# A change to a kernel

A Trainium2 kernel in raw Bass for eight cores. Each change is traced through the code before it is run; then its result is given, and at the end why.

## The inputs

From the reference program:

~~~python
D_MODEL = 2048
BATCH = 4
SEQ = 4096
DEPTH = 1
MLA_HEADS = 8
QK_NOPE_DIM = 128
QK_ROPE_DIM = 64
V_HEAD_DIM = 128
Q_LORA_RANK = 512
KV_LORA_RANK = 256
ROPE_THETA = 10000.0
Q_BLOCK = 128
DIL_PATTERNS = ((128, 1), (512, 4), (2048, 16))
DIL_GROUPS = 3
DIL_HEADS_PER_GROUP = 4
DIL_HEADS = DIL_GROUPS * DIL_HEADS_PER_GROUP
DIL_HEAD_DIM = 128
DIL_BLOCK = 128
ALIBI_MAX_BIAS = 8.0
D_FF = 5504
CONV_WIDTH = 3
NORM_EPS = 1e-6
MLA_Q_DIM = MLA_HEADS * (QK_NOPE_DIM + QK_ROPE_DIM)
MLA_KV_DIM = MLA_HEADS * (QK_NOPE_DIM + V_HEAD_DIM)
DIL_QKV_DIM = DIL_HEADS * DIL_HEAD_DIM
DIL_OUT_DIM = DIL_HEADS_PER_GROUP * DIL_HEAD_DIM
IN_SPLITS = (Q_LORA_RANK, KV_LORA_RANK, QK_ROPE_DIM, DIL_QKV_DIM, DIL_QKV_DIM, DIL_QKV_DIM, D_MODEL, D_MODEL)
D_IN = Q_LORA_RANK + KV_LORA_RANK + QK_ROPE_DIM + 3 * DIL_QKV_DIM + 2 * D_MODEL
kernel_name = 'hybrid_mla_dilated_convffn'
def setup_inputs(seed: int = 0) -> dict:
    key = jax.random.key(seed)
    ks = jax.random.split(key, 17)
    def w(k, shape, fan_in):
        return jax.random.normal(k, shape, jnp.float32) * (fan_in ** -0.5)
    def gain(k, shape):
        return 1.0 + 0.02 * jax.random.normal(k, shape, jnp.float32)
    return {
        'x': jax.random.normal(ks[0], (BATCH, SEQ, D_MODEL), jnp.float32),
        'attn_norm_g': gain(ks[1], (DEPTH, D_MODEL)),
        'w_in': w(ks[2], (DEPTH, D_MODEL, D_IN), D_MODEL),
        'b_gate': 0.02 * jax.random.normal(ks[3], (DEPTH, 2 * D_MODEL), jnp.float32),
        'q_norm_g': gain(ks[4], (DEPTH, Q_LORA_RANK)),
        'w_uq': w(ks[5], (DEPTH, Q_LORA_RANK, MLA_Q_DIM), Q_LORA_RANK),
        'kv_norm_g': gain(ks[6], (DEPTH, KV_LORA_RANK)),
        'w_ukv': w(ks[7], (DEPTH, KV_LORA_RANK, MLA_KV_DIM), KV_LORA_RANK),
        'w_o_mla': w(ks[8], (DEPTH, MLA_HEADS * V_HEAD_DIM, D_MODEL), MLA_HEADS * V_HEAD_DIM),
        'w_o_dil': w(ks[9], (DEPTH, DIL_OUT_DIM, D_MODEL), DIL_OUT_DIM),
        'w_out': w(ks[10], (DEPTH, D_MODEL, D_MODEL), D_MODEL),
        'ffn_norm_g': gain(ks[11], (DEPTH, D_MODEL)),
        'w_up': w(ks[12], (DEPTH, D_MODEL, 2 * D_FF), D_MODEL),
        'conv_w': w(ks[13], (DEPTH, CONV_WIDTH, 2 * D_FF), CONV_WIDTH),
        'conv_b': 0.02 * jax.random.normal(ks[14], (DEPTH, 2 * D_FF), jnp.float32),
        'w_down': w(ks[15], (DEPTH, D_FF, D_MODEL), D_FF),
        'final_norm_g': gain(ks[16], (D_MODEL,)),
    }
~~~

## The kernel

This version passes the check below. Parts that the changes do not touch are left out, as marked.

~~~python
import numpy as np
from contextlib import ExitStack
import concourse.bass as bass
import concourse.mybir as mybir
from concourse.bass_utils import run_bass_kernel_spmd
F32, BF16 = mybir.dt.float32, mybir.dt.bfloat16
AF = mybir.ActivationFunctionType
ALU = mybir.AluOpType
D = 2048
SEQ = 4096
NOWN = 2048
HALO0 = 2046
NEXT = NOWN + 2
D_FF = 5504
EPS = 1e-6
NEG = -30000.0
SC_MLA = 192.0 ** -0.5
SC_DIL = 128.0 ** -0.5
DILS = (1, 4, 16)
V_ATTN_G, V_FFN_G, V_FIN_G, V_Q_G, V_KV_G, V_BGATE, V_CONVB, V_CONVW, V_CTX, V_EPS, V_TINY, NVEC = \
    0, 16, 32, 48, 52, 54, 86, 172, 430, 431, 432, 433
DBG = {}
class T:
    __slots__ = ("name", "t", "lw", "rd")
    def __init__(self, name, t):
        self.name, self.t, self.lw, self.rd = name, t, None, []
class View:
    def __init__(self, parent, ap):
        self.p, self.t = parent, ap
    lw = property(lambda s: s.p.lw, lambda s, v: setattr(s.p, "lw", v))
    rd = property(lambda s: s.p.rd, lambda s, v: setattr(s.p, "rd", v))
class Op:
    __slots__ = ("eng", "fn", "reads", "writes", "dma", "key", "deps", "need_inc", "sem", "val",
                 "idx", "phase", "xdeps", "par")
    def __init__(self, eng, fn, reads, writes, dma, key, xdeps=None):
        self.eng, self.fn, self.reads, self.writes, self.dma, self.key = eng, fn, reads, writes, dma, key
        self.deps, self.need_inc, self.sem, self.val, self.xdeps = [], False, None, 0, xdeps or []
        self.par = False
class Prog:
    ENGS = ("pe", "act", "dve", "pool", "sp")
    def __init__(self, nc, es):
        self.nc, self.es = nc, es
        self.eobj = {"pe": nc.tensor, "act": nc.scalar, "dve": nc.vector, "pool": nc.gpsimd, "sp": nc.sync}
        self.esem = {e: es.enter_context(nc.semaphore("sem_" + e)) for e in self.ENGS}
        self.ecnt = {e: 0 for e in self.ENGS}
        self.ksem, self.kcnt = {}, {}
        self.waited = {e: {} for e in self.ENGS}
        self.ops, self.nops, self.phase = [], 0, 0
        self.last = {e: None for e in self.ENGS}
        self.pending_dma = []
        self.stores = []
        self.stats = {e: 0 for e in self.ENGS}
    def op(self, eng, fn, reads=(), writes=(), dma=False, key=None, xdeps=None):
        o = Op(eng, fn, list(reads), list(writes), dma, key, xdeps)
        o.idx, o.phase = self.nops, self.phase
        self.nops += 1
        self.ops.append(o)
        return o
    def dma(self, eng, out_ap, in_ap, reads=(), writes=(), key=None, par=False, **kw):
        assert key is not None
        o = self.op(eng, lambda E: E.dma_start(out=out_ap, in_=in_ap, **kw), reads, writes, True, key)
        o.par = par
        return o
    def _sem_for_key(self, key):
        if key not in self.ksem:
            self.ksem[key] = self.es.enter_context(self.nc.semaphore("k_" + key))
            self.kcnt[key] = 0
        return self.ksem[key]
    def end_phase(self):
# ... lines 70 to 115 left out
        for o in ops + bars:
            E = self.eobj[o.eng]
# ... lines 118 to 145 left out
class Ring:
    def __init__(self, tiles):
        self.tiles, self.i = tiles, 0
    def next(self):
        t = self.tiles[self.i % len(self.tiles)]
        self.i += 1
        return t
def build_program(stop_after=99, dbg=False):
    nc = bass.Bass("TRN2", target_bir_lowering=False)
    es = ExitStack()
    P = Prog(nc, es)
    def dram(name, shape, dt, kind):
        return nc.dram_tensor(name, list(shape), dt, kind=kind).ap()
    xT = dram("xT", [16, 128, 16, 256], F32, "ExternalInput")
    vecs_d = dram("vecs", [128, NVEC], F32, "ExternalInput")
    cos_d = dram("cosT", [64, SEQ], F32, "ExternalInput")
    sin_d = dram("sinT", [64, SEQ], F32, "ExternalInput")
    tri_d = dram("tri", [128, 128], F32, "ExternalInput")
    bm_d = dram("biasmat", [128, 12 * 2 * 128], F32, "ExternalInput")
    ident_d = dram("ident", [128, 128], F32, "ExternalInput")
    w_lat_d = dram("w_lat", [7, 128, 16 * 128], F32, "ExternalInput")
    w_dil_d = dram("w_dil", [36, 128, 16 * 128], F32, "ExternalInput")
    w_gate_d = dram("w_gate", [32, 128, 16 * 128], F32, "ExternalInput")
    w_uq_d = dram("w_uq", [16, 128, 4 * 128], F32, "ExternalInput")
    w_ukv_d = dram("w_ukv", [16, 128, 2 * 128], F32, "ExternalInput")
    w_omla_d = dram("w_omla", [16, 128, 8 * 128], F32, "ExternalInput")
    w_odil_d = dram("w_odil", [16, 128, 4 * 128], F32, "ExternalInput")
    w_out_d = dram("w_out", [16, 128, 16 * 128], F32, "ExternalInput")
    w_up_d = dram("w_up", [86, 128, 16 * 128], F32, "ExternalInput")
    w_dn0_d = dram("w_dn0", [16, 128, 22 * 128], F32, "ExternalInput")
    w_dn1_d = dram("w_dn1", [16, 128, 21 * 128], F32, "ExternalInput")
    outT = dram("outT", [4, 128, 16, 512], F32, "ExternalOutput")
    Hs = dram("Hs", [16, 128, 16, 256], BF16, "Internal")
    MOs = dram("MOs", [12, 128, NEXT], BF16, "Internal")
    Hs_T = T("Hs", None)
    MOs_T = T("MOs", None)
    def sb(ctx, name, shape, dt):
        return T(name, ctx.enter_context(nc.sbuf_tensor(name, list(shape), dt)))
    banks = [T("bank%d" % i, es.enter_context(nc.psum_tensor("bank%d" % i, [128, 512], F32))) for i in range(7)]
    tbank_t = es.enter_context(nc.psum_tensor("tbank", [128, 1024], BF16))
    tbank = T("tbank", tbank_t)
    tps = Ring([View(tbank, tbank_t[:, i * 128:(i + 1) * 128]) for i in range(8)])
    vecs = sb(es, "vecs_sb", [128, NVEC], F32)
    ones = sb(es, "ones_sb", [128, 128], BF16)
    tri = sb(es, "tri_sb", [128, 128], BF16)
    ident = sb(es, "ident_sb", [128, 128], BF16)
    P.dma("sp", vecs.t[:], vecs_d, writes=[vecs], key="c_vecs")
    P.dma("pool", tri.t[:], tri_d, writes=[tri], key="c_tri")
    P.dma("pool", ident.t[:], ident_d, writes=[ident], key="c_ident")
    P.op("dve", lambda E: E.memset(ones.t[:], 1.0), writes=[ones])
    ones32 = sb(es, "ones32_sb", [128, 128], F32)
    P.op("dve", lambda E: E.memset(ones32.t[:], 1.0), writes=[ones32])
    def dump(name, tile, shape2):
        d = dram("dbg_" + name, shape2, F32, "ExternalOutput")
        src = tile.t[:]
        if len(src.shape) == 3:
            d = d.rearrange("p (a b) -> p a b", a=src.shape[1])
        elif len(src.shape) == 4:
            d = d.rearrange("p (a b c) -> p a b c", a=src.shape[1], b=src.shape[2])
        P.dma("pool", d, src, reads=[tile], key="dbg_" + name)
    def sl(start, count, step):
        return slice(start, start + (count - 1) * step + 1, step)
    def vcol(c, n=128):
        return vecs.t[0:n, c:c + 1]
    def mm(out_T, out_ap, lhsT_ap, rhs_ap, start, stop, reads):
        P.op("pe", lambda E: E.matmul(out_ap, lhsT=lhsT_ap, rhs=rhs_ap, start=start, stop=stop),
             reads=reads, writes=[out_T])
    def act(out_T, out_ap, in_ap, func, reads, bias=None, scale=None):
        kw = {}
        if bias is not None:
            kw["bias"] = bias
        if scale is not None:
            kw["scale"] = scale
        P.op("act", lambda E: E.activation(out=out_ap, in_=in_ap, func=func, **kw), reads=reads, writes=[out_T])
    def tt(out_T, out_ap, in0, in1, op, reads, eng="dve"):
        P.op(eng, lambda E: E.tensor_tensor(out=out_ap, in0=in0, in1=in1, op=op), reads=reads, writes=[out_T])
    def stt(out_T, out_ap, in0, scalar, in1, op0, op1, reads):
        P.op("dve", lambda E: E.scalar_tensor_tensor(out=out_ap, in0=in0, scalar=scalar, in1=in1, op0=op0, op1=op1),
             reads=reads, writes=[out_T])
    def ts(out_T, out_ap, in0, s1, s2, op0, op1, reads):
        if s2 is None:
            P.op("dve", lambda E: E.tensor_scalar(out=out_ap, in0=in0, scalar1=s1, scalar2=None, op0=op0),
                 reads=reads, writes=[out_T])
        else:
            P.op("dve", lambda E: E.tensor_scalar(out=out_ap, in0=in0, scalar1=s1, scalar2=s2, op0=op0, op1=op1),
                 reads=reads, writes=[out_T])
    def recip(out_T, ap, reads):
        P.op("dve", lambda E: E.reciprocal(out=ap, in_=ap), reads=reads, writes=[out_T])
    def rstd_from_ss(ss_T, n, rs_T, inv_dim):
        act(rs_T, rs_T.t[:, 0:n], ss_T.t[:, 0:n], AF.Ln, [ss_T, vecs], bias=vcol(V_EPS), scale=inv_dim)
        act(rs_T, rs_T.t[:, 0:n], rs_T.t[:, 0:n], AF.Exp, [rs_T], scale=-0.5)
    TW = 256
    lat = ExitStack()
    cqn = sb(lat, "cqn", [128, 4, NEXT], BF16)
    ckvn = sb(lat, "ckvn", [128, 2, SEQ], BF16)
    kpe = sb(lat, "kpe", [64, SEQ], BF16)
    with ExitStack() as ph:
        wl = [sb(ph, "wl%d" % i, [128, 16, 128], BF16) for i in range(7)]
        for i in range(7):
            P.dma("pool", wl[i].t[:], w_lat_d[i].rearrange("p (k m) -> p k m", m=128), writes=[wl[i]], key="wl%d" % i)
        xr = Ring([sb(ph, "x1_%d" % i, [128, 16, TW], F32) for i in range(3)])
        sqr = Ring([sb(ph, "sq1_%d" % i, [128, 16, TW], BF16) for i in range(2)])
        hr = Ring([sb(ph, "h1_%d" % i, [128, 16, TW], BF16) for i in range(4)])
        rsr = Ring([sb(ph, "rs1_%d" % i, [128, TW], F32) for i in range(5)])
        raw = Ring([sb(ph, "raw1_%d" % i, [128, 4, TW], F32) for i in range(2)])
        sqs = Ring([sb(ph, "sqs1_%d" % i, [128, 4, TW], BF16) for i in range(2)])
        csr = Ring([sb(ph, "cs1_%d" % i, [64, 2, TW], F32) for i in range(4)])
        tmr = Ring([sb(ph, "tm1_%d" % i, [64, 2, TW], F32) for i in range(2)])
        pb = Ring(banks[0:5])
        ssb = Ring(banks[5:7])
        def stage_n(j):
            t0 = j * TW
            jt, jo = t0 // 512, t0 % 512
            xt = xr.next()
            P.dma("sp", xt.t[:], xT[j], writes=[xt], key="x1_%d" % (j % 3))
            cs = csr.next()
            P.dma("sp", cs.t[:, 0, :], cos_d[:, t0:t0 + TW], writes=[cs], key="cs1a_%d" % (j % 4))
            P.dma("sp", cs.t[:, 1, :], sin_d[:, t0:t0 + TW], writes=[cs], key="cs1b_%d" % (j % 4))
            sq = sqr.next()
            act(sq, sq.t[:], xt.t[:], AF.Square, [xt])
            ss = ssb.next()
            for kc in range(16):
                mm(ss, ss.t[:, 0:TW], ones.t[:], sq.t[:, kc, :], kc == 0, kc == 15, [ones, sq])
            rs = rsr.next()
            rstd_from_ss(ss, TW, rs, 1.0 / D)
            ht = hr.next()
            for kc in range(16):
                stt(ht, ht.t[:, kc, :], xt.t[:, kc, :], vcol(V_ATTN_G + kc), rs.t[:, 0:TW], ALU.mult, ALU.mult, [xt, rs, vecs])
            P.dma("pool", Hs[j], ht.t[:], reads=[ht], key="h1_%d" % (j % 4))
            return ht, cs
        def stage_l(j, ht, cs):
            t0 = j * TW
            def latent(chunks, gcol, nfeat, dst, dst_col, c0, n):
                rw, sqq = raw.next(), sqs.next()
                for ci, ch in enumerate(chunks):
                    b = pb.next()
                    for kc in range(16):
                        mm(b, b.t[:, 0:n], wl[ch].t[:, kc, :], ht.t[:, kc, c0:c0 + n], kc == 0, kc == 15, [wl[ch], ht])
                    act(rw, rw.t[:, ci, 0:n], b.t[:, 0:n], AF.Copy, [b])
                    act(sqq, sqq.t[:, ci, 0:n], b.t[:, 0:n], AF.Square, [b])
                s2 = ssb.next()
                for ci in range(len(chunks)):
                    mm(s2, s2.t[:, 0:n], ones.t[:], sqq.t[:, ci, 0:n], ci == 0, ci == len(chunks) - 1, [ones, sqq])
                r2 = rsr.next()
                rstd_from_ss(s2, n, r2, 1.0 / nfeat)
                for ci in range(len(chunks)):
                    stt(dst, dst.t[:, ci, dst_col:dst_col + n], rw.t[:, ci, 0:n], vcol(gcol + ci), r2.t[:, 0:n],
                        ALU.mult, ALU.mult, [rw, r2, vecs])
            if t0 + TW > HALO0:
                c0 = max(HALO0 - t0, 0)
                latent([0, 1, 2, 3], V_Q_G, 512, cqn, t0 + c0 - HALO0, c0, TW - c0)
            latent([4, 5], V_KV_G, 256, ckvn, t0, 0, TW)
            ba, bb = pb.next(), pb.next()
            for kc in range(16):
                mm(ba, ba.t[0:64, 0:TW], wl[6].t[:, kc, 0:64], ht.t[:, kc, :], kc == 0, kc == 15, [wl[6], ht])
            for kc in range(16):
                mm(bb, bb.t[0:64, 0:TW], wl[6].t[:, kc, 64:128], ht.t[:, kc, :], kc == 0, kc == 15, [wl[6], ht])
            tm = tmr.next()
            tt(tm, tm.t[:, 0, :], ba.t[0:64, 0:TW], cs.t[:, 0, :], ALU.mult, [ba, cs])
            tt(tm, tm.t[:, 1, :], bb.t[0:64, 0:TW], cs.t[:, 1, :], ALU.mult, [bb, cs])
            tt(kpe, kpe.t[:, t0:t0 + TW], tm.t[:, 0, :], tm.t[:, 1, :], ALU.add, [tm])
        NT1 = SEQ // TW
        LOOK1 = 2
        staged = [stage_n(j) for j in range(LOOK1)]
        for j in range(NT1):
            if j + LOOK1 < NT1:
                staged.append(stage_n(j + LOOK1))
            stage_l(j, *staged.pop(0))
        if dbg and stop_after == 1:
            dump("cqn", cqn, [128, 4 * NEXT])
            dump("ckvn", ckvn, [128, 2 * SEQ])
            dump("kpe", kpe, [64, SEQ])
        P.end_phase()
    if stop_after == 1:
        return nc, es, P
    QG = [(HALO0, 2)] + [(NOWN + 512 * i, 512) for i in range(4)]
    with ExitStack() as ph:
# ... lines 323 to 325 left out
        P.dma("pool", wuq_all.t[:], w_uq_d.rearrange("o p (k m) -> p o k m", m=128), writes=[wuq_all], key="wuq")
        wuq = [View(wuq_all, wuq_all.t[:, i]) for i in range(16)]
        wukv = [View(wukv_all, wukv_all.t[:, i]) for i in range(16)]
        cosq = sb(ph, "cosq", [64, NEXT], F32)
        sinq = sb(ph, "sinq", [64, NEXT], F32)
        P.dma("sp", cosq.t[:], cos_d[:, HALO0:SEQ], writes=[cosq], key="cosq")
        P.dma("sp", sinq.t[:], sin_d[:, HALO0:SEQ], writes=[sinq], key="sinq")
        khr = Ring([sb(ph, "kh%d" % i, [128, SEQ], BF16) for i in range(2)])
        vhr = Ring([sb(ph, "vh%d" % i, [128, SEQ], BF16) for i in range(2)])
        qnr = Ring([sb(ph, "qn%d" % i, [128, NEXT], BF16) for i in range(2)])
        qpr = Ring([sb(ph, "qp%d" % i, [64, NEXT], BF16) for i in range(2)])
        ptr = Ring([sb(ph, "pt%d" % i, [128, 512], BF16) for i in range(8)])
        tmr = Ring([sb(ph, "tm2_%d" % i, [64, 2, 512], F32) for i in range(2)])
        rzr = Ring([sb(ph, "rz%d" % i, [128, 512], F32) for i in range(2)])
        osr = Ring([sb(ph, "os%d" % i, [128, 512], BF16) for i in range(2)])
        pb = Ring(banks[0:3])
        ob = Ring([(banks[3], banks[4]), (banks[5], banks[6])])
        pend, LOOK = [], 6
        for h in range(8):
            wk, wv, wqn, wqp = wukv[2 * h], wukv[2 * h + 1], wuq[2 * h], wuq[2 * h + 1]
            Kh, Vh, qn, qp = khr.next(), vhr.next(), qnr.next(), qpr.next()
            for tg in range(8):
                b = pb.next()
                for kc in range(2):
                    mm(b, b.t[:, :], wk.t[:, kc, :], ckvn.t[:, kc, tg * 512:(tg + 1) * 512], kc == 0, kc == 1, [wk, ckvn])
                act(Kh, Kh.t[:, tg * 512:(tg + 1) * 512], b.t[:, :], AF.Copy, [b])
            for tg in range(8):
                b = pb.next()
                for i in range(4):
                    tb = tg * 4 + i
                    for kc in range(2):
                        mm(b, b.t[:, i * 128:(i + 1) * 128], ckvn.t[:, kc, tb * 128:(tb + 1) * 128], wv.t[:, kc, :],
                           kc == 0, kc == 1, [wv, ckvn])
                act(Vh, Vh.t[:, tg * 512:(tg + 1) * 512], b.t[:, :], AF.Copy, [b])
            for (q0, n) in QG:
                c0 = q0 - HALO0
                b = pb.next()
                for kc in range(4):
                    mm(b, b.t[:, 0:n], wqn.t[:, kc, :], cqn.t[:, kc, c0:c0 + n], kc == 0, kc == 3, [wqn, cqn])
                act(qn, qn.t[:, c0:c0 + n], b.t[:, 0:n], AF.Copy, [b])
                ba, bb = pb.next(), pb.next()
                for kc in range(4):
                    mm(ba, ba.t[0:64, 0:n], wqp.t[:, kc, 0:64], cqn.t[:, kc, c0:c0 + n], kc == 0, kc == 3, [wqp, cqn])
                for kc in range(4):
                    mm(bb, bb.t[0:64, 0:n], wqp.t[:, kc, 64:128], cqn.t[:, kc, c0:c0 + n], kc == 0, kc == 3, [wqp, cqn])
                tm = tmr.next()
                tt(tm, tm.t[:, 0, 0:n], ba.t[0:64, 0:n], cosq.t[:, c0:c0 + n], ALU.mult, [ba, cosq])
                tt(tm, tm.t[:, 1, 0:n], bb.t[0:64, 0:n], sinq.t[:, c0:c0 + n], ALU.mult, [bb, sinq])
                tt(qp, qp.t[:, c0:c0 + n], tm.t[:, 0, 0:n], tm.t[:, 1, 0:n], ALU.add, [tm])
            for (q0, n) in QG:
                kb_last = (q0 + n - 1) // 128
                Ob, Zb = ob.next()
                for kb in range(kb_last + 1):
                    k0 = kb * 128
                    qlo = max(q0, k0)
                    nn = q0 + n - qlo
                    cl = qlo - HALO0
                    S = pb.next()
                    mm(S, S.t[:, 0:nn], Kh.t[:, k0:k0 + 128], qn.t[:, cl:cl + nn], True, False, [Kh, qn])
                    mm(S, S.t[:, 0:nn], kpe.t[0:64, k0:k0 + 128], qp.t[0:64, cl:cl + nn], False, True, [kpe, qp])
                    Pt = ptr.next()
                    act(Pt, Pt.t[:, 0:nn], S.t[:, 0:nn], AF.Exp, [S, vecs],
                        bias=(vcol(V_CTX) if k0 < NOWN else None), scale=SC_MLA)
                    if qlo < k0 + 128:
                        m = min(q0 + n, k0 + 128) - qlo
                        off = qlo - k0
                        tt(Pt, Pt.t[:, 0:m], Pt.t[:, 0:m], tri.t[:, off:off + m], ALU.mult, [Pt, tri])
                    def stage_b(Ob=Ob, Zb=Zb, Vh=Vh, Pt=Pt, k0=k0, qlo=qlo, q0=q0, n=n, nn=nn, kb=kb, kb_last=kb_last, h=h):
                        mm(Ob, Ob.t[:, qlo - q0:n], Vh.t[:, k0:k0 + 128], Pt.t[:, 0:nn], kb == 0, kb == kb_last, [Vh, Pt])
                        mm(Zb, Zb.t[:, qlo - q0:n], ones.t[:], Pt.t[:, 0:nn], kb == 0, kb == kb_last, [ones, Pt])
                        if kb == kb_last:
                            rz, osb = rzr.next(), osr.next()
                            act(rz, rz.t[:, 0:n], Zb.t[:, 0:n], AF.Ln, [Zb, vecs], bias=vcol(V_TINY))
                            act(rz, rz.t[:, 0:n], rz.t[:, 0:n], AF.Exp, [rz], scale=-1.0)
                            tt(osb, osb.t[:, 0:n], Ob.t[:, 0:n], rz.t[:, 0:n], ALU.mult, [Ob, rz])
                            P.dma("sp", MOs[h][:, q0 - HALO0:q0 - HALO0 + n], osb.t[:, 0:n], reads=[osb],
                                  key="os%d" % ((osr.i - 1) % 2))
                    pend.append(stage_b)
                    while len(pend) > LOOK:
                        pend.pop(0)()
        while pend:
            pend.pop(0)()
        P.end_phase()
    if stop_after == 2:
        with ExitStack() as ph:
            mo_dbg = sb(ph, "mo_dbg", [128, 12, NEXT], BF16)
            P.dma("sp", mo_dbg.t[:], MOs.rearrange("c p t -> p c t"), writes=[mo_dbg], key="modbg")
            dump("mo", mo_dbg, [128, 12 * NEXT])
            P.end_phase()
        return nc, es, P
    lat.close()
    with ExitStack() as ph:
        bm = sb(ph, "bm", [128, 12, 256], F32)
        hr = Ring([sb(ph, "h3_%d" % i, [128, 2, 16, 256], BF16) for i in range(2)])
        wr = Ring([sb(ph, "w3_%d" % i, [128, 16, 128], BF16) for i in range(12)])
        qT = [sb(ph, "dq%d" % g, [128, 2560], BF16) for g in range(3)]
        KBASE = (1536, 1024, 0)
        kT = [sb(ph, "dk%d" % g, [128, SEQ - KBASE[g]], BF16) for g in range(3)]
        vT = [sb(ph, "dv%d" % g, [128, SEQ - KBASE[g]], BF16) for g in range(3)]
        Uacc = sb(ph, "uacc", [128, NEXT], F32)
        Zacc = sb(ph, "zacc", [128, NEXT], F32)
        dout = sb(ph, "dout", [128, NEXT], BF16)
        vbr = Ring([sb(ph, "vb%d" % i, [128, 128], BF16) for i in range(24)])
        ptr = Ring([sb(ph, "pt3_%d" % i, [128, 256], BF16) for i in range(10)])
        tmr = Ring([sb(ph, "tm3_%d" % i, [128, 256], F32) for i in range(4)])
        pb = Ring(banks[0:4])
        sring = Ring(banks[0:3])
        ob = Ring([(banks[3], banks[4]), (banks[5], banks[6])])
        pend, LOOK = [], 6
        wcnt = [0]
        def prefetch(s):
            wt = {}
            for kind in range(3):
                for g in range(3):
                    w = wr.next()
                    mo = kind * 12 + g * 4 + s
                    P.dma("pool", w.t[:], w_dil_d[mo].rearrange("p (k m) -> p k m", m=128), writes=[w],
                          key="w3_%d" % (wcnt[0] % 12))
                    wcnt[0] += 1
                    wt[(kind, g)] = w
            hts = [load_h(0), load_h(1)]
            return wt, hts
        def load_h(j):
            ht = hr.next()
            P.dma("sp", ht.t[:], Hs[2 * j:2 * j + 2].rearrange("a p k t -> p a k t"), writes=[ht], key="h3_%d" % ((hr.i - 1) % 2))
            return ht
        pf = prefetch(0)
        P.dma("sp", bm.t[:], bm_d.rearrange("p (h c) -> p h c", h=12), writes=[bm], key="bm")
        for s in range(4):
# ... lines 455 to 477 left out
            for g in range(3):
# ... lines 479 to 504 left out
                for (r, n, qa, qb, has_prev) in units:
# ... lines 506 to 510 left out
                    S = sring.next()
# ... lines 512 to 531 left out
                    us = qtok - HALO0
                    def stage_b(vbs=vbs, Pt=Pt, nq=nq, us=us, g=g, dil=dil):
                        Ob, Zb = ob.next()
                        for i, (vb, which) in enumerate(vbs):
                            mm(Ob, Ob.t[:, 0:nq], vb.t[:], Pt.t[:, which * 128:which * 128 + nq], i == 0, i == len(vbs) - 1, [vb, Pt])
                        for i, (vb, which) in enumerate(vbs):
                            mm(Zb, Zb.t[:, 0:nq], ones.t[:], Pt.t[:, which * 128:which * 128 + nq], i == 0, i == len(vbs) - 1,
                               [ones, Pt])
                        u_ap = Uacc.t[:, sl(us, nq, dil)]
                        z_ap = Zacc.t[:, sl(us, nq, dil)]
                        if g == 0:
                            P.op("dve", lambda E, o=u_ap, i=Ob.t[:, 0:nq]: E.tensor_copy(out=o, in_=i), reads=[Ob], writes=[Uacc])
                            P.op("dve", lambda E, o=z_ap, i=Zb.t[:, 0:nq]: E.tensor_copy(out=o, in_=i), reads=[Zb], writes=[Zacc])
                        else:
                            tt(Uacc, u_ap, Ob.t[:, 0:nq], u_ap, ALU.add, [Ob, Uacc])
                            tt(Zacc, z_ap, Zb.t[:, 0:nq], z_ap, ALU.add, [Zb, Zacc])
# ... lines 548 to 566 left out
    with ExitStack() as ph:
        NC = 514
# ... lines 569 to 578 left out
        tmr = Ring([sb(ph, "tm4_%d" % i, [128, NC], F32) for i in range(4)])
# ... lines 580 to 583 left out
        pb = Ring(banks[0:5])
        wc = [0, 0]
        def wload(dram_ap, kcn):
            w = wr.next()
            P.dma("pool", w.t[:, 0:kcn, :], dram_ap.rearrange("p (k m) -> p k m", m=128), writes=[w],
                  key="w4_%d" % (wc[0] % 8))
            wc[0] += 1
            return w
        sqr = Ring([sb(ph, "sq4_%d" % i, [128, NC], BF16) for i in range(3)])
        ss_main, ss_halo = banks[5], banks[6]
        def load_h_mo(it):
            jt = (NOWN + it * 512) // 256
            P.dma("sp", hs.t[:, :, 2:258], Hs[jt], writes=hsc, key="h4", par=True)
            P.dma("sp", hs.t[:, :, 258:NC], Hs[jt + 1], writes=hsc, key="h4", par=True)
            if it == 0:
                P.dma("sp", hs.t[:, :, 0:2], Hs[7][:, :, 254:256], writes=hsc, key="h4", par=True)
            P.dma("sp", mo.t[:, :, 2:NC], MOs[:, :, 2 + it * 512:2 + (it + 1) * 512].rearrange("c p t -> p c t"),
                  writes=[mo], key="mo4")
            if it == 0:
                P.dma("sp", mo.t[:, :, 0:2], MOs[:, :, 0:2].rearrange("c p t -> p c t"), writes=[mo], key="mo4")
        def load_x(it):
            jt = (NOWN + it * 512) // 256
            P.dma("sp", xs.t[:, :, 2:258], xT[jt], writes=[xs], key="x4")
            P.dma("sp", xs.t[:, :, 258:NC], xT[jt + 1], writes=[xs], key="x4")
            if it == 0:
                P.dma("sp", xs.t[:, :, 0:2], xT[7][:, :, 254:256], writes=[xs], key="x4")
        load_h_mo(0)
        load_x(0)
        for it in range(4):
            segs = ([(0, 2)] if it == 0 else []) + [(2, 512)]
            lo = segs[0][0]
            def linear(w, kcn, rhs_T, rhs_of_kc):
                outs = []
                for (c, n) in segs:
                    b = pb.next()
                    for kc in range(kcn):
                        rT = rhs_T[kc] if isinstance(rhs_T, list) else rhs_T
                        mm(b, b.t[:, 0:n], w.t[:, kc, :], rhs_of_kc(kc, c, n), kc == 0, kc == kcn - 1, [w, rT])
                    outs.append((b, c, n))
                return outs
            def sumsq_then(m, lagq, seglist):
                sq = sqr.next()
                c_lo = seglist[0][0]
                act(sq, sq.t[:, c_lo:NC], xs.t[:, m, c_lo:NC], AF.Square, [xs])
                def emit(m=m, sq=sq):
                    for (c, n) in seglist:
                        sbk = ss_halo if n == 2 else ss_main
                        mm(sbk, sbk.t[:, 0:n], ones.t[:], sq.t[:, c:c + n], m == 0, m == 15, [ones, sq])
                lagq.append(emit)
                while len(lagq) > 1:
                    lagq.pop(0)()
            def rstd_cols(rs, seglist):
                for (c, n) in seglist:
                    sbk = ss_halo if n == 2 else ss_main
                    act(rs, rs.t[:, c:c + n], sbk.t[:, 0:n], AF.Ln, [sbk, vecs], bias=vcol(V_EPS), scale=1.0 / D)
                    act(rs, rs.t[:, c:c + n], rs.t[:, c:c + n], AF.Exp, [rs], scale=-0.5)
# ... lines 640 to 729 left out
def _wtile(W):
    K, M = W.shape
    return np.ascontiguousarray(W.reshape(K // 128, 128, M // 128, 128).transpose(2, 1, 0, 3)).reshape(M // 128, 128, (K // 128) * 128)
def _pvec(v):
    return np.asarray(v, np.float32).reshape(-1, 128).T
def _constants():
    tri = (np.arange(128)[:, None] <= np.arange(128)[None, :]).astype(np.float32)
    ident = np.eye(128, dtype=np.float32)
    slopes = (2.0 ** (-8.0 * np.arange(1, 13, dtype=np.float32) / 12.0)).astype(np.float32)
    k = np.arange(128, dtype=np.float32)[:, None]
    q = np.arange(128, dtype=np.float32)[None, :]
    bm = np.zeros((128, 12, 2, 128), np.float32)
    for g in range(3):
        for s in range(4):
            hd = g * 4 + s
            sl = slopes[hd] * DILS[g]
            bm[:, hd, 0, :] = np.where(k <= q, -sl * (q - k), NEG)
            bm[:, hd, 1, :] = np.where(k >= q, -sl * (q + 128.0 - k), NEG)
    return tri, ident, bm.reshape(128, -1)
def _rope_tables(half):
    pos = np.arange(SEQ, dtype=np.float64) - (0.0 if half == 1 else float(NOWN))
    pos = np.maximum(pos, 0.0)
    inv_freq = 10000.0 ** (-np.arange(0, 64, 2, dtype=np.float64) / 64.0)
    ang = pos[None, :] * inv_freq[:, None]
    c, s = np.cos(ang).astype(np.float32), np.sin(ang).astype(np.float32)
    return np.concatenate([c, c], 0), np.concatenate([-s, s], 0)
_CACHE = {}
def kernel(x, attn_norm_g, w_in, b_gate, q_norm_g, w_uq, kv_norm_g, w_ukv, w_o_mla, w_o_dil, w_out, ffn_norm_g,
           w_up, conv_w, conv_b, w_down, final_norm_g):
    f = lambda a: np.asarray(a, np.float32)
    x, w_in, w_uq, w_ukv = f(x), f(w_in)[0], f(w_uq)[0], f(w_ukv)[0]
    swap = np.concatenate([np.arange(32, 64), np.arange(0, 32)])
    w_lat = _wtile(np.concatenate([w_in[:, 0:832], w_in[:, 768:832][:, swap]], 1))
    w_dil = _wtile(w_in[:, 832:5440])
    w_gate = _wtile(w_in[:, 5440:9536])
    uq = w_uq.reshape(512, 8, 192)
    uq_ext = np.concatenate([uq[:, :, 0:128], uq[:, :, 128:192], uq[:, :, 128:192][:, :, swap]], 2).reshape(512, 8 * 256)
    shared = {
        "w_lat": w_lat, "w_dil": w_dil, "w_gate": w_gate, "w_uq": _wtile(uq_ext), "w_ukv": _wtile(w_ukv),
        "w_omla": _wtile(f(w_o_mla)[0]), "w_odil": _wtile(f(w_o_dil)[0]), "w_out": _wtile(f(w_out)[0]),
        "w_up": _wtile(f(w_up)[0]), "w_dn0": _wtile(f(w_down)[0][0:2816]), "w_dn1": _wtile(f(w_down)[0][2816:]),
    }
    tri, ident, bm = _constants()
    shared.update({"tri": tri, "ident": ident, "biasmat": bm})
    vec_common = np.concatenate([
        _pvec(f(attn_norm_g)[0]), _pvec(f(ffn_norm_g)[0]), _pvec(f(final_norm_g)), _pvec(f(q_norm_g)[0]),
        _pvec(f(kv_norm_g)[0]), _pvec(f(b_gate)[0]), _pvec(f(conv_b)[0]),
        f(conv_w)[0].reshape(3, 86, 128).transpose(2, 0, 1).reshape(128, 258)], 1)
    in_maps = []
    for c in range(8):
        b, half = c // 2, c % 2
        if half == 1:
            xl = x[b]
        else:
            xl = np.concatenate([np.zeros((NOWN, D), np.float32), x[b, :NOWN]], 0)
        xt = np.ascontiguousarray(xl.reshape(16, 256, 16, 128).transpose(0, 3, 2, 1))
        extra = np.zeros((128, 3), np.float32)
        extra[:, 0] = 0.0 if half == 1 else NEG
        extra[:, 1] = EPS
        extra[:, 2] = 1e-18
        cosT, sinT = _rope_tables(half)
        m = dict(shared)
        m.update({"xT": xt, "vecs": np.ascontiguousarray(np.concatenate([vec_common, extra], 1)), "cosT": cosT, "sinT": sinT})
        in_maps.append(m)
    if _CACHE.get("maps_only"):
        return in_maps
    if "nc" not in _CACHE:
        _CACHE["nc"] = build_program()
    nc = _CACHE["nc"][0]
# ... lines 799 to 806 left out
~~~

## The check

Each version is built for the chip and then run in the instruction-level simulator with its race detector on. The run must end, and the outputs must be finite and agree with the reference within bounds. A version can fail by a data race, a semaphore race, a deadlock, NaN or inf, wrong values, a read of memory that it has not written, or a refusal by the build. The simulator fills memory that was never written with NaN and refuses most reads of bytes that still belong to an earlier tile.

## Change 1, to the kernel above

~~~diff
--- before.py
+++ after.py
@@ -163,6 +163,7 @@
     tri_d = dram("tri", [128, 128], F32, "ExternalInput")
     bm_d = dram("biasmat", [128, 12 * 2 * 128], F32, "ExternalInput")
     ident_d = dram("ident", [128, 128], F32, "ExternalInput")
+    fold_d = dram("fold", [128, 128], F32, "ExternalInput")
     w_lat_d = dram("w_lat", [7, 128, 16 * 128], F32, "ExternalInput")
     w_dil_d = dram("w_dil", [36, 128, 16 * 128], F32, "ExternalInput")
     w_gate_d = dram("w_gate", [32, 128, 16 * 128], F32, "ExternalInput")
@@ -181,7 +182,9 @@
     MOs_T = T("MOs", None)
     def sb(ctx, name, shape, dt):
         return T(name, ctx.enter_context(nc.sbuf_tensor(name, list(shape), dt)))
-    banks = [T("bank%d" % i, es.enter_context(nc.psum_tensor("bank%d" % i, [128, 512], F32))) for i in range(7)]
+    wide = [es.enter_context(nc.psum_tensor("wide%d" % i, [128, 1024], F32)) for i in range(3)]
+    banks = [T("bank%d" % i, wide[i // 2][:, (i % 2) * 512:(i % 2) * 512 + 512]) for i in range(6)]
+    banks.append(T("bank6", es.enter_context(nc.psum_tensor("bank6", [128, 512], F32))[:]))
     tbank_t = es.enter_context(nc.psum_tensor("tbank", [128, 1024], BF16))
     tbank = T("tbank", tbank_t)
     tps = Ring([View(tbank, tbank_t[:, i * 128:(i + 1) * 128]) for i in range(8)])
@@ -193,8 +196,8 @@
     P.dma("pool", tri.t[:], tri_d, writes=[tri], key="c_tri")
     P.dma("pool", ident.t[:], ident_d, writes=[ident], key="c_ident")
     P.op("dve", lambda E: E.memset(ones.t[:], 1.0), writes=[ones])
-    ones32 = sb(es, "ones32_sb", [128, 128], F32)
-    P.op("dve", lambda E: E.memset(ones32.t[:], 1.0), writes=[ones32])
+    fold = sb(es, "fold_sb", [128, 128], F32)
+    P.dma("sp", fold.t[:], fold_d, writes=[fold], key="c_fold")
     def dump(name, tile, shape2):
         d = dram("dbg_" + name, shape2, F32, "ExternalOutput")
         src = tile.t[:]
@@ -207,8 +210,9 @@
         return slice(start, start + (count - 1) * step + 1, step)
     def vcol(c, n=128):
         return vecs.t[0:n, c:c + 1]
-    def mm(out_T, out_ap, lhsT_ap, rhs_ap, start, stop, reads):
-        P.op("pe", lambda E: E.matmul(out_ap, lhsT=lhsT_ap, rhs=rhs_ap, start=start, stop=stop),
+    def mm(out_T, out_ap, lhsT_ap, rhs_ap, start, stop, reads, shared=False):
+        kw = {"skip_group_check": True} if shared else {}
+        P.op("pe", lambda E: E.matmul(out_ap, lhsT=lhsT_ap, rhs=rhs_ap, start=start, stop=stop, **kw),
              reads=reads, writes=[out_T])
     def act(out_T, out_ap, in_ap, func, reads, bias=None, scale=None):
         kw = {}
@@ -238,7 +242,7 @@
     lat = ExitStack()
     cqn = sb(lat, "cqn", [128, 4, NEXT], BF16)
     ckvn = sb(lat, "ckvn", [128, 2, SEQ], BF16)
-    kpe = sb(lat, "kpe", [64, SEQ], BF16)
+    kpe = sb(lat, "kpe", [128, SEQ], BF16)
     with ExitStack() as ph:
         wl = [sb(ph, "wl%d" % i, [128, 16, 128], BF16) for i in range(7)]
         for i in range(7):
@@ -249,8 +253,9 @@
         rsr = Ring([sb(ph, "rs1_%d" % i, [128, TW], F32) for i in range(5)])
         raw = Ring([sb(ph, "raw1_%d" % i, [128, 4, TW], F32) for i in range(2)])
         sqs = Ring([sb(ph, "sqs1_%d" % i, [128, 4, TW], BF16) for i in range(2)])
-        csr = Ring([sb(ph, "cs1_%d" % i, [64, 2, TW], F32) for i in range(4)])
-        tmr = Ring([sb(ph, "tm1_%d" % i, [64, 2, TW], F32) for i in range(2)])
+        csr = Ring([sb(ph, "cs1_%d" % i, [128, TW], F32) for i in range(4)])
+        tmr = Ring([sb(ph, "tm1_%d" % i, [128, TW], F32) for i in range(2)])
+        folds = []
         pb = Ring(banks[0:5])
         ssb = Ring(banks[5:7])
         def stage_n(j):
@@ -259,8 +264,8 @@
             xt = xr.next()
             P.dma("sp", xt.t[:], xT[j], writes=[xt], key="x1_%d" % (j % 3))
             cs = csr.next()
-            P.dma("sp", cs.t[:, 0, :], cos_d[:, t0:t0 + TW], writes=[cs], key="cs1a_%d" % (j % 4))
-            P.dma("sp", cs.t[:, 1, :], sin_d[:, t0:t0 + TW], writes=[cs], key="cs1b_%d" % (j % 4))
+            P.dma("sp", cs.t[0:64, :], cos_d[:, t0:t0 + TW], writes=[cs], key="cs1a_%d" % (j % 4))
+            P.dma("sp", cs.t[64:128, :], sin_d[:, t0:t0 + TW], writes=[cs], key="cs1b_%d" % (j % 4))
             sq = sqr.next()
             act(sq, sq.t[:], xt.t[:], AF.Square, [xt])
             ss = ssb.next()
@@ -295,15 +300,16 @@
                 c0 = max(HALO0 - t0, 0)
                 latent([0, 1, 2, 3], V_Q_G, 512, cqn, t0 + c0 - HALO0, c0, TW - c0)
             latent([4, 5], V_KV_G, 256, ckvn, t0, 0, TW)
-            ba, bb = pb.next(), pb.next()
+            ba = pb.next()
             for kc in range(16):
-                mm(ba, ba.t[0:64, 0:TW], wl[6].t[:, kc, 0:64], ht.t[:, kc, :], kc == 0, kc == 15, [wl[6], ht])
-            for kc in range(16):
-                mm(bb, bb.t[0:64, 0:TW], wl[6].t[:, kc, 64:128], ht.t[:, kc, :], kc == 0, kc == 15, [wl[6], ht])
+                mm(ba, ba.t[:, 0:TW], wl[6].t[:, kc, :], ht.t[:, kc, :], kc == 0, kc == 15, [wl[6], ht])
             tm = tmr.next()
-            tt(tm, tm.t[:, 0, :], ba.t[0:64, 0:TW], cs.t[:, 0, :], ALU.mult, [ba, cs])
-            tt(tm, tm.t[:, 1, :], bb.t[0:64, 0:TW], cs.t[:, 1, :], ALU.mult, [bb, cs])
-            tt(kpe, kpe.t[:, t0:t0 + TW], tm.t[:, 0, :], tm.t[:, 1, :], ALU.add, [tm])
+            tt(tm, tm.t[:], ba.t[:, 0:TW], cs.t[:], ALU.mult, [ba, cs])
+            def fold_in(tm=tm, t0=t0):
+                b = pb.next()
+                mm(b, b.t[:, 0:TW], fold.t[:], tm.t[:], True, True, [fold, tm])
+                act(kpe, kpe.t[:, t0:t0 + TW], b.t[:, 0:TW], AF.Copy, [b])
+            folds.append(fold_in)
         NT1 = SEQ // TW
         LOOK1 = 2
         staged = [stage_n(j) for j in range(LOOK1)]
@@ -311,6 +317,10 @@
             if j + LOOK1 < NT1:
                 staged.append(stage_n(j + LOOK1))
             stage_l(j, *staged.pop(0))
+            while len(folds) > 1:
+                folds.pop(0)()
+        while folds:
+            folds.pop(0)()
         if dbg and stop_after == 1:
             dump("cqn", cqn, [128, 4 * NEXT])
             dump("ckvn", ckvn, [128, 2 * SEQ])
@@ -326,85 +336,150 @@
         P.dma("pool", wuq_all.t[:], w_uq_d.rearrange("o p (k m) -> p o k m", m=128), writes=[wuq_all], key="wuq")
         wuq = [View(wuq_all, wuq_all.t[:, i]) for i in range(16)]
         wukv = [View(wukv_all, wukv_all.t[:, i]) for i in range(16)]
-        cosq = sb(ph, "cosq", [64, NEXT], F32)
-        sinq = sb(ph, "sinq", [64, NEXT], F32)
-        P.dma("sp", cosq.t[:], cos_d[:, HALO0:SEQ], writes=[cosq], key="cosq")
-        P.dma("sp", sinq.t[:], sin_d[:, HALO0:SEQ], writes=[sinq], key="sinq")
+        csq = sb(ph, "csq", [128, NEXT], F32)
+        P.dma("sp", csq.t[0:64, :], cos_d[:, HALO0:SEQ], writes=[csq], key="cosq")
+        P.dma("sp", csq.t[64:128, :], sin_d[:, HALO0:SEQ], writes=[csq], key="sinq")
+        VP = 136
         khr = Ring([sb(ph, "kh%d" % i, [128, SEQ], BF16) for i in range(2)])
-        vhr = Ring([sb(ph, "vh%d" % i, [128, SEQ], BF16) for i in range(2)])
+        vhr = Ring([sb(ph, "vh%d" % i, [128, 32, VP], BF16) for i in range(2)])
         qnr = Ring([sb(ph, "qn%d" % i, [128, NEXT], BF16) for i in range(2)])
-        qpr = Ring([sb(ph, "qp%d" % i, [64, NEXT], BF16) for i in range(2)])
-        ptr = Ring([sb(ph, "pt%d" % i, [128, 512], BF16) for i in range(8)])
-        tmr = Ring([sb(ph, "tm2_%d" % i, [64, 2, 512], F32) for i in range(2)])
-        rzr = Ring([sb(ph, "rz%d" % i, [128, 512], F32) for i in range(2)])
-        osr = Ring([sb(ph, "os%d" % i, [128, 512], BF16) for i in range(2)])
-        pb = Ring(banks[0:3])
-        ob = Ring([(banks[3], banks[4]), (banks[5], banks[6])])
-        pend, LOOK = [], 6
-        for h in range(8):
+        qpr = Ring([sb(ph, "qp%d" % i, [128, NEXT], BF16) for i in range(2)])
+        ptr = Ring([sb(ph, "pt%d" % i, [128, 1024], BF16) for i in range(5)])
+        zrr = Ring([sb(ph, "zr%d" % i, [128, 4], F32) for i in range(2)])
+        onr = Ring([sb(ph, "on%d" % i, [128, 4, 128], BF16) for i in range(2)])
+        osr = Ring([sb(ph, "os%d" % i, [128, 512], BF16) for i in range(3)])
+        for v in vhr.tiles:
+            P.op("dve", lambda E, v=v: E.memset(v.t[:, :, 128:129], 1.0), writes=[v])
+        Ow = wide[2][:].rearrange("p (s c) -> p s c", c=256)
+        Ob = (banks[4], banks[5])
+        sring = Ring([(wide[0], banks[0], banks[1]), (wide[1], banks[2], banks[3])])
+        def head_units(h, pr):
             wk, wv, wqn, wqp = wukv[2 * h], wukv[2 * h + 1], wuq[2 * h], wuq[2 * h + 1]
             Kh, Vh, qn, qp = khr.next(), vhr.next(), qnr.next(), qpr.next()
-            for tg in range(8):
-                b = pb.next()
+            units = []
+            def k_unit(tg):
+                b = pr.next()
                 for kc in range(2):
                     mm(b, b.t[:, :], wk.t[:, kc, :], ckvn.t[:, kc, tg * 512:(tg + 1) * 512], kc == 0, kc == 1, [wk, ckvn])
-                act(Kh, Kh.t[:, tg * 512:(tg + 1) * 512], b.t[:, :], AF.Copy, [b])
-            for tg in range(8):
-                b = pb.next()
+                P.op("dve", lambda E: E.tensor_copy(out=Kh.t[:, tg * 512:(tg + 1) * 512], in_=b.t[:, :]), reads=[b], writes=[Kh])
+            def v_unit(tg):
+                b = pr.next()
                 for i in range(4):
                     tb = tg * 4 + i
                     for kc in range(2):
                         mm(b, b.t[:, i * 128:(i + 1) * 128], ckvn.t[:, kc, tb * 128:(tb + 1) * 128], wv.t[:, kc, :],
                            kc == 0, kc == 1, [wv, ckvn])
-                act(Vh, Vh.t[:, tg * 512:(tg + 1) * 512], b.t[:, :], AF.Copy, [b])
-            for (q0, n) in QG:
-                c0 = q0 - HALO0
-                b = pb.next()
+                P.op("dve", lambda E: E.tensor_copy(out=Vh.t[:, tg * 4:tg * 4 + 4, 0:128],
+                                                    in_=b.t[:, :].rearrange("p (a b) -> p a b", b=128)), reads=[b], writes=[Vh])
+            def qn_unit(c0, n):
+                b = pr.next()
                 for kc in range(4):
                     mm(b, b.t[:, 0:n], wqn.t[:, kc, :], cqn.t[:, kc, c0:c0 + n], kc == 0, kc == 3, [wqn, cqn])
-                act(qn, qn.t[:, c0:c0 + n], b.t[:, 0:n], AF.Copy, [b])
-                ba, bb = pb.next(), pb.next()
+                P.op("dve", lambda E: E.tensor_copy(out=qn.t[:, c0:c0 + n], in_=b.t[:, 0:n]), reads=[b], writes=[qn])
+            def qp_unit(c0, n):
+                b = pr.next()
                 for kc in range(4):
-                    mm(ba, ba.t[0:64, 0:n], wqp.t[:, kc, 0:64], cqn.t[:, kc, c0:c0 + n], kc == 0, kc == 3, [wqp, cqn])
-                for kc in range(4):
-                    mm(bb, bb.t[0:64, 0:n], wqp.t[:, kc, 64:128], cqn.t[:, kc, c0:c0 + n], kc == 0, kc == 3, [wqp, cqn])
-                tm = tmr.next()
-                tt(tm, tm.t[:, 0, 0:n], ba.t[0:64, 0:n], cosq.t[:, c0:c0 + n], ALU.mult, [ba, cosq])
-                tt(tm, tm.t[:, 1, 0:n], bb.t[0:64, 0:n], sinq.t[:, c0:c0 + n], ALU.mult, [bb, sinq])
-                tt(qp, qp.t[:, c0:c0 + n], tm.t[:, 0, 0:n], tm.t[:, 1, 0:n], ALU.add, [tm])
+                    mm(b, b.t[:, 0:n], wqp.t[:, kc, :], cqn.t[:, kc, c0:c0 + n], kc == 0, kc == 3, [wqp, cqn])
+                tt(qp, qp.t[:, c0:c0 + n], b.t[:, 0:n], csq.t[:, c0:c0 + n], ALU.mult, [b, csq])
+            for tg in range(8):
+                units.append(lambda tg=tg: k_unit(tg))
             for (q0, n) in QG:
-                kb_last = (q0 + n - 1) // 128
-                Ob, Zb = ob.next()
-                for kb in range(kb_last + 1):
-                    k0 = kb * 128
-                    qlo = max(q0, k0)
-                    nn = q0 + n - qlo
-                    cl = qlo - HALO0
-                    S = pb.next()
-                    mm(S, S.t[:, 0:nn], Kh.t[:, k0:k0 + 128], qn.t[:, cl:cl + nn], True, False, [Kh, qn])
-                    mm(S, S.t[:, 0:nn], kpe.t[0:64, k0:k0 + 128], qp.t[0:64, cl:cl + nn], False, True, [kpe, qp])
+                units.append(lambda c0=q0 - HALO0, n=n: qn_unit(c0, n))
+                units.append(lambda c0=q0 - HALO0, n=n: qp_unit(c0, n))
+            for tg in range(8):
+                units.append(lambda tg=tg: v_unit(tg))
+            return (Kh, Vh, qn, qp), units
+        def s_block(Sb, s_ap, Kh, qn, qp, k0, cl, nn):
+            mm(Sb, s_ap, Kh.t[:, k0:k0 + 128], qn.t[:, cl:cl + nn], True, False, [Kh, qn])
+            mm(Sb, s_ap, kpe.t[:, k0:k0 + 128], qp.t[:, cl:cl + nn], False, True, [kpe, qp])
+        later = []
+        def finish(h, c0, n, nq):
+            zr, on, os_ = zrr.next(), onr.next(), osr.next()
+            ns = (n + 127) // 128
+            P.op("dve", lambda E: E.tensor_scalar(out=zr.t[0:nq, 0:ns], in0=Ow[0:nq, 0:ns, 128], scalar1=vcol(V_TINY, nq),
+                                                  scalar2=None, op0=ALU.add), reads=[Ob[0], Ob[1], vecs], writes=[zr])
+            P.op("dve", lambda E: E.reciprocal(out=zr.t[0:nq, 0:ns], in_=zr.t[0:nq, 0:ns]), reads=[zr], writes=[zr])
+            P.op("dve", lambda E: E.tensor_tensor(out=on.t[0:nq, 0:ns, :], in0=Ow[0:nq, 0:ns, 0:128],
+                                                  in1=zr.t[0:nq, 0:ns].unsqueeze(2).to_broadcast([nq, ns, 128]), op=ALU.mult),
+                 reads=[Ob[0], Ob[1], zr], writes=[on])
+            def out():
+                for j in range(ns):
+                    P.op("pe", lambda E, j=j: E.transpose(tbank_t[:, j * 128:j * 128 + nq], on.t[0:nq, j, :], ident.t[0:nq, 0:nq]),
+                         reads=[on, ident], writes=[tbank])
+                P.op("dve", lambda E: E.tensor_copy(out=os_.t[:, 0:n], in_=tbank_t[:, 0:n]), reads=[tbank], writes=[os_])
+                P.dma("sp", MOs[h][:, c0:c0 + n], os_.t[:, 0:n], reads=[os_], key="os%d" % ((osr.i - 1) % 3))
+            later.append([2, out])
+        cur, units = head_units(0, Ring([banks[0], banks[1], banks[2], banks[3], banks[6]]))
+        for u in units:
+            u()
+        pend, LAG = [], 2
+        for h in range(8):
+            Kh, Vh, qn, qp = cur
+            nxt, fill = head_units(h + 1, Ring([banks[6]])) if h < 7 else (None, [])
+            stepn, total = 0, 55
+            def step_end():
+                nonlocal stepn
+                stepn += 1
+                for e in later:
+                    e[0] -= 1
+                while later and later[0][0] <= 0:
+                    later.pop(0)[1]()
+                while fill and len(fill) * total > 26 * (total - stepn):
+                    fill.pop(0)()
+                while len(pend) > LAG:
+                    pend.pop(0)()
+            for (q0, n) in QG[1:]:
+                c0 = q0 - HALO0
+                nfull = q0 // 128
+                for kb in range(0, nfull + 4, 2):
+                    sw, s0, s1 = sring.next()
                     Pt = ptr.next()
-                    act(Pt, Pt.t[:, 0:nn], S.t[:, 0:nn], AF.Exp, [S, vecs],
-                        bias=(vcol(V_CTX) if k0 < NOWN else None), scale=SC_MLA)
-                    if qlo < k0 + 128:
-                        m = min(q0 + n, k0 + 128) - qlo
-                        off = qlo - k0
-                        tt(Pt, Pt.t[:, 0:m], Pt.t[:, 0:m], tri.t[:, off:off + m], ALU.mult, [Pt, tri])
-                    def stage_b(Ob=Ob, Zb=Zb, Vh=Vh, Pt=Pt, k0=k0, qlo=qlo, q0=q0, n=n, nn=nn, kb=kb, kb_last=kb_last, h=h):
-                        mm(Ob, Ob.t[:, qlo - q0:n], Vh.t[:, k0:k0 + 128], Pt.t[:, 0:nn], kb == 0, kb == kb_last, [Vh, Pt])
-                        mm(Zb, Zb.t[:, qlo - q0:n], ones.t[:], Pt.t[:, 0:nn], kb == 0, kb == kb_last, [ones, Pt])
-                        if kb == kb_last:
-                            rz, osb = rzr.next(), osr.next()
-                            act(rz, rz.t[:, 0:n], Zb.t[:, 0:n], AF.Ln, [Zb, vecs], bias=vcol(V_TINY))
-                            act(rz, rz.t[:, 0:n], rz.t[:, 0:n], AF.Exp, [rz], scale=-1.0)
-                            tt(osb, osb.t[:, 0:n], Ob.t[:, 0:n], rz.t[:, 0:n], ALU.mult, [Ob, rz])
-                            P.dma("sp", MOs[h][:, q0 - HALO0:q0 - HALO0 + n], osb.t[:, 0:n], reads=[osb],
-                                  key="os%d" % ((osr.i - 1) % 2))
+                    parts = []
+                    for j, Sb in ((0, s0), (1, s1)):
+                        k0 = (kb + j) * 128
+                        off = max(k0 - q0, 0)
+                        s_block(Sb, Sb.t[:, off:512], Kh, qn, qp, k0, c0 + off, 512 - off)
+                        parts.append((kb + j, j, off))
+                    bias = vcol(V_CTX) if kb * 128 < NOWN else None
+                    kw = {"bias": bias} if bias is not None else {}
+                    if kb < nfull:
+                        P.op("act", lambda E, sw=sw, Pt=Pt, kw=kw: E.activation(out=Pt.t[:], in_=sw[:], func=AF.Exp, scale=SC_MLA, **kw),
+                             reads=[s0, s1, vecs], writes=[Pt])
+                    else:
+                        for (k, j, off) in parts:
+                            act(Pt, Pt.t[:, 512 * j + off:512 * j + 512], sw[:, 512 * j + off:512 * j + 512], AF.Exp,
+                                [s0, s1], scale=SC_MLA)
+                        for (k, j, off) in parts:
+                            tt(Pt, Pt.t[:, 512 * j + off:512 * j + off + 128], Pt.t[:, 512 * j + off:512 * j + off + 128],
+                               tri.t[:], ALU.mult, [Pt, tri])
+                    def stage_b(Pt=Pt, Vh=Vh, parts=parts, nfull=nfull, h=h, c0=c0):
+                        for (k, j, off) in parts:
+                            for sub in range(off // 128, 4):
+                                mm(Ob[sub // 2], Ow[:, sub, 0:129], Pt.t[:, 512 * j + sub * 128:512 * j + sub * 128 + 128],
+                                   Vh.t[:, k, 0:129], k == 0 and sub % 2 == 0, k == nfull + sub, [Vh, Pt], shared=True)
+                        if parts[-1][0] == nfull + 3:
+                            finish(h, c0, 512, 128)
                     pend.append(stage_b)
-                    while len(pend) > LOOK:
-                        pend.pop(0)()
+                    step_end()
+            sw, s0, s1 = sring.next()
+            Pt = ptr.next()
+            for kb in range(16):
+                s_block(s0, s0.t[:, 2 * kb:2 * kb + 2], Kh, qn, qp, kb * 128, 0, 2)
+            act(Pt, Pt.t[:, 0:32], s0.t[:, 0:32], AF.Exp, [s0, vecs], bias=vcol(V_CTX), scale=SC_MLA)
+            tt(Pt, Pt.t[:, 30:32], Pt.t[:, 30:32], tri.t[:, 126:128], ALU.mult, [Pt, tri])
+            def halo_b(Pt=Pt, Vh=Vh, h=h):
+                for kb in range(16):
+                    mm(Ob[0], Ow[0:2, 0, 0:129], Pt.t[:, 2 * kb:2 * kb + 2], Vh.t[:, kb, 0:129], kb == 0, kb == 15, [Vh, Pt])
+                finish(h, 0, 2, 2)
+            pend.append(halo_b)
+            step_end()
+            while fill:
+                fill.pop(0)()
+            cur = nxt
         while pend:
             pend.pop(0)()
+        while later:
+            later.pop(0)[1]()
         P.end_phase()
     if stop_after == 2:
         with ExitStack() as ph:
@@ -770,7 +845,8 @@
         "w_up": _wtile(f(w_up)[0]), "w_dn0": _wtile(f(w_down)[0][0:2816]), "w_dn1": _wtile(f(w_down)[0][2816:]),
     }
     tri, ident, bm = _constants()
-    shared.update({"tri": tri, "ident": ident, "biasmat": bm})
+    fold = (np.arange(128)[:, None] % 64 == np.arange(128)[None, :] % 64).astype(np.float32)
+    shared.update({"tri": tri, "ident": ident, "biasmat": bm, "fold": fold})
     vec_common = np.concatenate([
         _pvec(f(attn_norm_g)[0]), _pvec(f(ffn_norm_g)[0]), _pvec(f(final_norm_g)), _pvec(f(q_norm_g)[0]),
         _pvec(f(kv_norm_g)[0]), _pvec(f(b_gate)[0]), _pvec(f(conv_b)[0]),
~~~

### Trace

1. The hunks, in order.
   - `fold_d` is a new input, and `ones32` becomes `fold`, a [128,128] F32 loaded under key `c_fold`.
   - `banks` 0–5 become halves of three [128,1024] F32 tensors `wide`.
   - `mm` gains `shared`.
   - `kpe` grows to 128 rows.
   - Phase 1: cos and sin are stacked in one `cs`. One 128-row matmul replaces two, and a delayed `fold_in` writes `kpe`.
   - Phase 2: `csq`, `Vh` [128,32,136] with a ones column, `Pt` [128,1024] ×5, and `zrr`, `onr`, `osr` (3). `head_units` fills the next head, and `finish`/`out` normalise, transpose into `tbank` and store. The halo is one separate step.
   - Host: `fold` is added to `shared`.

2. PSUM space. Each `wide` is 4096 bytes per partition, two banks, so three take six. `bank6` takes 2048 and `tbank` 1024×2 = 2048, eight banks in all. Each half starts on a 2 KiB boundary and keeps its own `T`, so the space closes exactly.

3. Phase 1 rope. `fold[k,m]` is 1 when k%64 == m%64, so `kpe[m]` = tm[m%64] + tm[m%64+64], which is the old sum in both halves of the rows. With `qp` = [q·cos; qswap·sin], 128-row contraction gives the old dot product. Both matmul operands are F32 in SBUF. `tmr` has two slots: after `stage_l(1)` the list is [0,1] and fold 0 is emitted, before `stage_l(2)` reuses slot 0. After j=15 the last loop drains it. All 128 rows of `cs` and `csq` are loaded by their two DMAs.

4. Does the delayed emission of lambdas capture wrong names? `k_unit`'s `tg`, `b` and `Kh` are locals of their own calls; `exp` binds `sw=sw, Pt=Pt, kw=kw`; the transpose binds `j=j`. `stepn` lives in `build_program`, so `nonlocal` is valid. None is captured late.

5. Accumulation in `Ow`. Sub-blocks sit at columns 0, 256, 512 and 768, two per bank. At k=0, sub 0 starts and clears bank 4's written bits; sub 1 has start False. The Trainium skill's PSUM page says a matmul without the first flag overwrites where the bit is clear, and that one first matmul per bank with disjoint columns is a working idiom. Thus sub 1 overwrites at k=0 and adds later; bank 5 likewise. For nfull=16, k=17 has off=128 and covers subs 1–3; stop falls at k=nfull+sub. Halo groups in `s0` each finish before the next clears bits, and the data stays.

6. Masks and reads. Pairs start on even kb and nfull is 16, 20, 24 or 28, so no pair straddles the context boundary. Diagonal exp reads only columns off:512, which were written. The halo's block 15 has offset 2046−1920 = 126, matching `tri.t[:, 126:128]`. `Vh` column 128 is memset and 0:128 come from `v_unit`; 129–135 are never read. A fully masked halo gives 0 times 1/1e-18 = 0, which is finite.

7. Operands and space. The transpose writes BF16 from BF16 `on`, in even counts starting on word boundaries. DVE instructions take one PSUM tensor at most. The [128,1024] exp reads two banks, each ordered through `[s0, s1]`. Phase 2 loses one rope table, `tm2` and `rz`, and gains about 6 KiB elsewhere, so it shrinks.

8. Fill against pending work. Step counts are 10+12+14+16+1 = 53; at step 53 the fill bound is 26·2/55, below 1, so it is empty. V units start at fill 19, while the old head's last `stage_b` calls come out at steps 1 and 2 of the new head. `Vh` of the old head is safe. `Pt` slot i returns at i+5, after its `stage_b` at i+2.

9. The store key. The line is `P.dma("sp", MOs[h][:, c0:c0 + n], os_.t[:, 0:n], reads=[os_], key="os%d" % ((osr.i - 1) % 3))`. `os_` is drawn in `finish`, but `osr.i` is read in `out`, two steps later. Can another `finish` come between? Within a head, groups are at least 10 steps apart, so no. At the head's end: G4's `stage_b` is pushed at step 52, the halo's at 53. G4's `finish` runs at step 1 of the next head, the halo's at step 2, and G4's `out` at step 3. So yes.

10. Numbers for head 0. Finishes draw indices 0–4. G4 is index 3, tile os0; the halo is index 4, tile os1. When G4's `out` runs, `osr.i` is 5, so its key is os1, not os0. The halo's `out` at step 4 also uses os1. Semaphore k_os1 therefore counts index 1 (to 16), G4 (to 32), halo (to 48), over two tiles.

11. Is there an order between those DMAs? G4's store depends on its copy into tile os0; the halo's on its copy into os1, whose previous reader is index 1. Neither printed dependence makes the halo's store wait for G4's. Index 6 reuses tile os0, so its DVE copy must wait for G4's store, k_os1 ≥ 32. The halo's sixteen increments can be pending then. Likewise the copy of index 4 waits for k_os1 ≥ 16 while G4's increments are already possible. The Trainium skill's DMA page states that two DMAs in flight sharing a semaphore can pass a wait through the later one's early completions, and that issue on one queue does not order completions.

12. Could `end_phase` chain DMAs of one key? Its lines are left out; `__init__` keeps only `ksem` and `kcnt` per key. The printed non-`par` shared keys, `x4` and `mo4`, write one tile each and so are ordered by that tile. Nothing printed orders G4's store before the halo's.

13. Weighing. Layout, accumulation, masks and closures hold. The one fault is the store key read late, met in every head: two unordered stores share a semaphore with an intermediate wait. The forecast is a semaphore race. Output values would probably be right in timing, and hidden chaining in `end_phase` is the remaining route to a pass.

Verdict before the run: it fails with a semaphore race (chance of passing: 30 in 100).

### Result

The version failed with a semaphore race.

~~~text
SemaphoreRace: SP (I-4764) increments semaphore 136:k_os1 from 16 to 32 and is not ordered after DVE (I-4788)'s wait for it >= 16, which can be met by SP (I-4061) (incremented it to 16) and also by this update: on hardware the wait may pass after either.
~~~

## Trying a fix

Steps 9 to 11 found it. In head 0, SP I-4061 is the store of index 1, SP I-4764 G4's store of tile os0 and DVE I-4788 the halo's copy into os1. The repair must take the key when `finish` draws the tile; the other printed ring keys are read at once.

~~~diff
--- before.py
+++ after.py
@@ -396,4 +396,5 @@
         def finish(h, c0, n, nq):
             zr, on, os_ = zrr.next(), onr.next(), osr.next()
+            slot = (osr.i - 1) % 3
             ns = (n + 127) // 128
             P.op("dve", lambda E: E.tensor_scalar(out=zr.t[0:nq, 0:ns], in0=Ow[0:nq, 0:ns, 128], scalar1=vcol(V_TINY, nq),
@@ -408,5 +409,5 @@
                          reads=[on, ident], writes=[tbank])
                 P.op("dve", lambda E: E.tensor_copy(out=os_.t[:, 0:n], in_=tbank_t[:, 0:n]), reads=[tbank], writes=[os_])
-                P.dma("sp", MOs[h][:, c0:c0 + n], os_.t[:, 0:n], reads=[os_], key="os%d" % ((osr.i - 1) % 3))
+                P.dma("sp", MOs[h][:, c0:c0 + n], os_.t[:, 0:n], reads=[os_], key="os%d" % slot)
             later.append([2, out])
         cur, units = head_units(0, Ring([banks[0], banks[1], banks[2], banks[3], banks[6]]))
~~~

`slot` is a local of each `finish` call, so tile and key now turn together. The next store on a key follows a copy into the same tile, and that copy waits for the tile's previous store. Each wait then counts only ordered increments. No memory or semaphore is added. What remains is a fault that the race report hid, such as a value error in the new rope, halo or transpose path; steps 3, 5 and 6 speak against one. Chance of passing: 88 in 100.

The patched version passed the check.

The pass confirms the cause: taking the key at the draw removes the reported race, and no second fault showed. The patched version was not run on a chip. The patch cures the fault: it adds no wait of its own, only points each store at its own tile's semaphore, and gives up no part of the change. No other printed place needs it.

## Why change 1 failed

The rule: a wait on a shared semaphore proves one store complete only if every other increment that could meet it is ordered after the wait or after the increments it counts. The message reports the first order as missing; nothing printed gives the second, because G4's store waits for a copy into tile os0 and not for index 1's store. The Trainium skill's DMA page gives the hazard on trn2. A chip could overwrite os1 while index 1's store still reads it; that was not run.

The first kernel computed its key in the same call of `stage_b` that drew the tile with `osr.next()`.

The trace in hindsight. Step 10 decided it, building on step 9's two-step delay. Step 11's second case, the copy of index 4 waiting for "k_os1 ≥ 16", fits the reported counts; its first case, index 6 waiting for 32, is not in the message.

Step 12 left open whether `end_phase`, partly left out, chains DMAs that share a key. The result shows that no such chaining put G4's increments after the wait for 16. The remark in step 13 that values would probably be right is a guess: no run tested it apart from the race. The values of the patched version did pass the check.

To carry over. When a store is deferred into a closure, check that a semaphore key computed from a ring's counter is taken when the tile is drawn; count whether another draw from that ring can fall between the two, especially where a group takes fewer steps than the delay, as the one-step halo does here.
